# A change to a kernel

A Trainium2 kernel in raw Bass. Each change is traced through the code before it is run; then its result is given, and at the end why.

## The inputs

From the reference program:

~~~python
D_MODEL = 2048
BATCH = 1
SEQ = 256
DEPTH = 1
N_MIXERS = 2
EPS = 1e-6
ML_HEADS = 8
ML_DQK = 128
ML_DV = 256
ML_CHUNK = 64
GATE_CAP = 15.0
SW_HEADS = 32
SW_KV_HEADS = 4
SW_HEAD_DIM = 64
SW_WINDOW = 128
SW_BLOCK = 128
D_FF = 5632
CONV_WIDTH = 3
kernel_name = "hybrid_mlstm_swa_convffn_adaln"
_drawn_inputs = setup_inputs
def setup_inputs(seed: int = 0) -> dict:
    key = jax.random.key(seed)
    ks = jax.random.split(key, 24)
    D, F = D_MODEL, D_FF
    H = ML_HEADS
    ml_in = 2 * H * ML_DQK + 2 * H * ML_DV + 2 * H
    sw_in = (SW_HEADS + 2 * SW_KV_HEADS) * SW_HEAD_DIM
    def nrm(k, shape, scale):
        return jax.random.normal(k, shape, jnp.float32) * scale
    f_bias = jnp.linspace(3.0, 6.0, H, dtype=jnp.float32)
    gate_bias = jnp.concatenate([nrm(ks[4], (H,), 0.1), f_bias + nrm(ks[5], (H,), 0.1)])
    return {
        "x": nrm(ks[0], (BATCH, SEQ, D), 1.0),
        "c": nrm(ks[1], (BATCH, D), 1.0),
        "l0_w_mod": nrm(ks[2], (D, 6 * D), 0.5 * D ** -0.5),
        "l0_b_mod": nrm(ks[3], (6 * D,), 0.01),
        "l0_w_in": nrm(ks[6], (D, ml_in), D ** -0.5),
        "l0_gate_bias": gate_bias,
        "l0_h_norm": 1.0 + nrm(ks[7], (H * ML_DV,), 0.02),
        "l0_w_out": nrm(ks[8], (H * ML_DV, D), (H * ML_DV) ** -0.5),
        "l0_w_up": nrm(ks[9], (D, 2 * F), D ** -0.5),
        "l0_conv_w": nrm(ks[10], (CONV_WIDTH, 2 * F), CONV_WIDTH ** -0.5),
        "l0_conv_b": nrm(ks[11], (2 * F,), 0.01),
        "l0_w_down": nrm(ks[12], (F, D), F ** -0.5),
        "l1_w_mod": nrm(ks[13], (D, 6 * D), 0.5 * D ** -0.5),
        "l1_b_mod": nrm(ks[14], (6 * D,), 0.01),
        "l1_w_qkv": nrm(ks[15], (D, sw_in), D ** -0.5),
        "l1_q_norm": 1.0 + nrm(ks[16], (SW_HEAD_DIM,), 0.02),
        "l1_k_norm": 1.0 + nrm(ks[17], (SW_HEAD_DIM,), 0.02),
        "l1_sinks": nrm(ks[18], (SW_HEADS,), 1.0),
        "l1_w_out": nrm(ks[19], (SW_HEADS * SW_HEAD_DIM, D), (SW_HEADS * SW_HEAD_DIM) ** -0.5),
        "l1_w_up": nrm(ks[20], (D, 2 * F), D ** -0.5),
        "l1_conv_w": nrm(ks[21], (CONV_WIDTH, 2 * F), CONV_WIDTH ** -0.5),
        "l1_conv_b": nrm(ks[22], (2 * F,), 0.01),
        "l1_w_down": nrm(ks[23], (F, D), F ** -0.5),
    }
def setup_inputs(seed=0):
    import zlib
    import numpy as np
    out = dict(_drawn_inputs(seed))
    spreads = {}
    factors = {'l0_b_mod': 4.938, 'l0_h_norm': 78.974, 'l0_conv_b': 87.613}
    for name, (base, spread) in spreads.items():
        noise = np.random.default_rng([zlib.crc32(name.encode()), seed]).standard_normal(out[name].shape)
        drawn = base * np.exp(spread * noise) if base else spread * noise
        out[name] = __import__('jax').numpy.asarray(drawn.astype(out[name].dtype))
    for name, factor in factors.items():
        out[name] = (out[name] * factor).astype(out[name].dtype)
    return out
~~~

## The kernel

This version passes the check below. Parts that the changes do not touch are left out, as marked.

~~~python
import concourse.bass as bass
from concourse import mybir
from contextlib import ExitStack
def hybrid_mlstm_convffn_adaln_kernel(nc, x_d, c_d, w_mod, b_mod, w_in, gate_bias, h_norm, w_out,
                                      w_up, conv_w, conv_b, w_down, out_d):
    f32 = mybir.dt.float32
    f32r = mybir.dt.float32r
    ALU = mybir.AluOpType
    ACT = mybir.ActivationFunctionType
    ds = bass.ds
    P = 128
    SEQ, D = x_d.shape[1], x_d.shape[2]
    TB = SEQ // P
    KT = D // P
    H = gate_bias.shape[0] // 2
    DV = h_norm.shape[0] // H
# ... lines 17 to 21 left out
    QUARTER = 512
# ... lines 23 to 25 left out
    K_FIRST = 6
    PAIRS = (K_FIRST // 2, (KT - K_FIRST) // 2)
    PASS = ([("V", j) for j in range(4)] + [("O", j) for j in range(4)]
# ... lines 29 to 31 left out
    STRIPS = len(PASS[0])
    V_PASS1 = STRIPS * PAIRS[0]
    V_VO = V_PASS1 + 4 * PAIRS[1]
    V_OUT = V_PASS1 + STRIPS * PAIRS[1]
# ... lines 36 to 43 left out
    N_UNITS = u
    F_TILE = [0, 16, 32]
    OUT_ORDER = [(0, 0), (0, 1), (0, 2), (1, 0), (1, 1), (1, 2), (0, 3), (1, 3)] \
# ... lines 47 to 57 stand in the diff
                              36, 38)] \
        + [V_OUT + f for f in (2, 4, 5, 7, 9, 10, 12, 13, 15, 17, 19, 21, 23, 26, 28)]
    assert len(MOD_SLOT) == 3 * KT
# ... lines 61 to 74 left out
    with ExitStack() as ctx:
        def sem(name):
            return ctx.enter_context(nc.semaphore(name))
        KB = 1024
        BASE = (nc.sbuf_base + 63) // 64 * 64
        def place(name, shape, offset, dt=f32):
            return nc.alloc_sbuf_tensor_at(name, shape, dt, offset=BASE + offset)
# ... lines 82 to 84 left out
        m0 = place("m0", [P, 8, 2 * M0_COLS], 0)
# ... lines 86 to 89 left out
        acc = place("acc", [P, 2, D], 80 * KB)
# ... lines 91 to 94 left out
        hm_hi, hm_lo = hm[:, :, 0, :], hm[:, :, 1, :]
        hm_full = place("hm_full", [P, KT, 2, SEQ], 120 * KB)
        xnT = hm_full[:, :, 1, :]
        mod_wide = place("mod_wide", [P, 2, D], 136 * KB)
        o_acc = place("o_acc", [P, H, TB, DV], 152 * KB)
        o_hi = place("o_hi", [P, KT * SEQ], 152 * KB, f32r)
# ... lines 101 to 105 left out
        V_END = 168 * KB + 4 * H * TB * (DV + 1)
# ... lines 107 to 111 left out
        tail = V_END + 16 * KB
# ... lines 113 to 135 left out
        ident = place("ident", [P, P], tail)
        ones = place("ones", [P, P], tail + 512)
        wg = place("wg", [P, 4, 4, 4 * H], tail + 2 * KB, f32r)
        ones_r = place("ones_r", [P, P], tail + KB, f32r)
        g1_hi = place("g1_hi", [P, QUARTER], 116 * KB, f32r)
# ... lines 141 to 146 stand in the diff
        y_tmp = place("y_tmp", [P, TB, QUARTER], tail + 2 * KB)
        cT = place("cT", [P, KT], tail + 6144)
        hnT = place("hnT", [P, KT], tail + 6208)
        cvT = place("cvT", [P, 4 * 2 * FT], tail + 6272)
        scale_p = place("scale_p", [P, KT], tail + 7680)
        shift_p = place("shift_p", [P, KT], tail + 7744)
        small = place("small", [P, 14, TB], tail + 7808)
# ... lines 154 to 156 left out
        ps = ctx.enter_context(nc.psum_tensor("ps", [P, 8, 512], f32))
        m_rows_d = nc.dram_tensor("m_rows", [H, SEQ], f32, kind="Internal").ap()
        c_in, hn_in, cv_in, gb_in = sem("c_in"), sem("hn_in"), sem("cv_in"), sem("gb_in")
        sp_began = sem("sp_began")
# ... lines 161 to 168 stand in the diff
        half_in = [sem(f"half_in{s}") for s in range(8)]
        raw_in = [sem(f"raw_in{s}") for s in range(4)]
        raw_done = sem("raw_done")
        w_hi_made = sem("w_hi_made")
# ... lines 173 to 180 left out
        colsum_done = sem("colsum_done")
        silu_c = sem("silu_c")
        params_T = sem("params_T")
        params_made = sem("params_made")
        sc_made = sem("sc_made")
# ... lines 186 to 192 left out
        y_last, z_made, diag_made, rstd_row, t_made = (sem("y_last"), sem("z_made"), sem("diag_made"),
                                                       sem("rstd_row"), sem("t_made"))
        hm_hi_made, hm_scaled, hm_made = sem("hm_hi_made"), sem("hm_scaled"), sem("hm_made")
# ... lines 196 to 225 left out
        RAW0 = 8
        SUM_BANK = (3, 0)
        def m0_adds(i):
            return (1,) if i % 2 == 0 else (0, 1)
        def m0_added(i):
            return sum(len(m0_adds(j)) for j in range(i + 1)), sum(2 - len(m0_adds(j)) for j in range(i + 1))
# ... lines 232 to 246 left out
        def strip_of(vh):
            n = int(vh >= V_PASS1)
            m, kp = divmod(vh - n * V_PASS1, PAIRS[n])
# ... lines 250 to 255 stand in the diff
                buf = v if kind == "V" else o_acc
                return [buf[:, 2 * j:2 * j + 2, t, 0:DV] for t in range(TB)]
            f = (H if kind == "Q" else 0) + 4 * j
            return [kq_rows[:, f:f + 4, t, :] for t in range(TB)]
        def bank_heads(n, m, b):
            heads = 2 if PASS[n][m - n * STRIPS][0] in "VO" else 4
# ... lines 262 to 272 left out
        def b_src(w, row, col):
            return w[ds(row, 4 * P), ds(col, QUARTER)].rearrange("(k p) n -> p k n", p=P)
        block = ctx.enter_context(nc.Block())
        @block.sync
        def _(sp):
            def load(use, src, shape_k, plus=0):
                if use < U_OUT + 3:
                    sp.wait_ge(raw_done, RAW0 + V_OUT - 6 + 2 * (use - U_OUT) + 2)
                else:
                    if use == U_OUT + 3:
                        sp.wait_ge(mod_done, 2 + MOD_WIDE)
                    sp.wait_ge(raw_done, plus * 2 + 2 * use + 2)
                sp.sem_inc(sp_began, 1)
                dst = raw[:, use % 4, :].rearrange("p (k n) -> p k n", k=shape_k)
                sp.dma_start(dst, src).then_inc(raw_in[use % 4], 16)
            def load_mod(m, tile, col, plus=0):
                k = m - MODS_ALONE
                dst, landed, _ = mod_place(k)
                if MOD_WIDE + 2 <= k < MOD_WIDE + 4:
                    sp.wait_ge(half_done, V_OUT)
                elif MOD_WIDE + 4 <= k < 3 * KT:
                    sp.wait_ge(mod_done, k - 1)
                elif k >= MOD_WIDE or k < K_THREE + 2:
                    sp.wait_ge(mod_done, k + 1)
                elif k == K_THREE + 2:
                    sp.wait_ge(raw_done, RAW0 + V_SIX)
                else:
                    sp.wait_ge(mod_done, 2 + k - 3 + 1)
                sp.sem_inc(sp_began, 1)
                sp.dma_start(dst, w_mod[mod_rows(tile), col:col + D]).then_inc(landed, 16)
            def wait_m0(i):
                added, summed = m0_added(i)
                sp.wait_ge(m0_used, added)
                sp.wait_ge(m0_summed, summed)
            def load_m0(i):
# ... lines 308 to 313 stand in the diff
            def load_m1(i):
                n, rows = i // KT, (i % KT) * P
                if i < 3:
                    sp.wait_ge(xn_made, TB)
                elif i < 6:
                    wait_m0((14, 14, 15)[i - 3])
                else:
                    sp.wait_ge(m1_used, i - 5)
                col = MOD_ORDER[n] + M0_COLS
                sp.dma_start(m1[i % 6][:], w_mod[rows:rows + P, col:col + M1_COLS])\
                  .then_inc(m1_in[i % 6], 16)
            def load_half(vh):
                n, m, kp = strip_of(vh)
                kind, j = PASS[n][m - n * STRIPS]
                col = STRIP_COL[kind] + QUARTER * j
                if vh < 8:
                    wait_m0((8, 9, 9, 10, 11, 11, 12, 13)[vh])
                elif vh < V_SIX + 6:
                    sp.wait_ge(raw_done, RAW0 + vh - 8 + 1)
                else:
                    sp.wait_ge(raw_done, RAW0 + vh - 6 + 1)
                sp.dma_start(raw_half(vh)
                             .rearrange("p (k n) -> p k n", k=2),
                             w_in[2 * kp * P:2 * (kp + 1) * P, col:col + QUARTER]
                             .rearrange("(k p) n -> p k n", p=P)).then_inc(half_in[vh % 8], 16)
            def load_due_mods(vh):
                for k in range(3 * KT):
                    if MOD_LOAD[k] == vh:
                        if k < 2:
                            sp.wait_ge(m1_used, 2 * KT)
# ... lines 344 to 347 left out
            sp.dma_start(c_rows[:], c_d[0, :].rearrange("(k p) -> k p", p=P)).then_inc(c_in, 16)
            for t in range(TB):
                sp.dma_start(x[:, t, :], x_d[0, t * P:(t + 1) * P, :]).then_inc(x_in[t], 16)
# ... lines 351 to 360 left out
            for r in range(16):
                load_due_mods(V_OUT + 2 * r)
                load_due_mods(V_OUT + 2 * r + 1)
                if r == 10:
                    sp.wait_ge(hT_ready, H)
                    for t in range(TB):
                        sp.dma_start(x[:, t, :], x_d[0, t * P:(t + 1) * P, :]).then_inc(x_in[t], 16)
# ... lines 368 to 373 left out
            def load_g2(tile, plus=0):
                sp.wait_ge(mod_done, 2 + 3 * KT + tile + plus)
                sp.sem_inc(sp_began, 1)
# ... lines 377 to 385 left out
            for r in range(4):
                sp.wait_ge(raw_done, RAW0 + V_UP + 5 + r)
# ... lines 388 to 403 left out
            with sp.Fori(0, CHUNKS[2] // 2) as i:
# ... lines 405 to 407 left out
            for q in range(4):
                for t in range(TB):
                    sp.wait_ge(x_added, 2 + 2 * (4 + q) + t + 1)
                    sp.dma_start(out_d[0, t * P:(t + 1) * P, q * QUARTER:(q + 1) * QUARTER],
                                 x[:, t, q * QUARTER:(q + 1) * QUARTER]).then_inc(out_stored, 16)
            sp.wait_ge(out_stored, 16 * 4 * TB)
        @block.gpsimd
        def _(pool):
            pool.sem_inc(raw_done, RAW0)
# ... lines 417 to 422 left out
            nc.gpsimd.affine_select(out=ident[:], in_=ident[:], compare_op=ALU.not_equal, fill=1.0,
                                    base=0, pattern=[[-1, P]], channel_multiplier=1)\
                     .then_inc(consts_made, 1)
# ... lines 426 to 431 stand in the diff
                col = MOD_ORDER[n]
                pool.dma_start(acc[0:1, n % 2, :], b_mod[col:col + D].rearrange("(a n) -> a n", a=1))\
                    .then_inc(acc_ready[n % 2], 16)
            pool.wait_ge(sq_made, TB)
            nc.gpsimd.tensor_scalar(ms, ss, 1.0 / D, EPS, ALU.mult, ALU.add).then_inc(ms_made, 1)
            pool.wait_ge(ms_made, 1)
            nc.gpsimd.tensor_tensor(rstd, ms, minus_half, ALU.pow).then_inc(rstd_made, 1)
            pool.wait_ge(colsum_done, 4)
            clear_acc(2)
            pool.wait_ge(colsum_done, 6)
            clear_acc(3)
            pool.wait_ge(consts_made, 4)
            nc.gpsimd.tensor_copy(ones_r[:], ones[:]).then_inc(ones_r_made, 1)
# ... lines 445 to 447 left out
            for n in range(4):
                for j in range(2):
# ... lines 450 to 454 left out
                    nc.gpsimd.tensor_tensor(lo, src, hi.bitcast(f32), ALU.subtract).then_inc(wg_made, 1)
# ... lines 456 to 483 left out
            def add_y(i):
                for t in range(TB):
                    pool.wait_ge(y_scaled, 4 + 2 * i + t + 1)
                    part = x[:, t, ds(i * QUARTER, QUARTER)]
                    nc.gpsimd.tensor_tensor(part, part, y_tmp[:, t, :], ALU.add).then_inc(x_added, 1)
# ... lines 489 to 493 left out
            pool.wait_ge(colsum_done, 10)
# ... lines 495 to 497 left out
            for n, tiles in enumerate(CHUNKS):
                with pool.Fori(0, tiles // 2) as i:
                    for k in range(2):
# ... lines 501 to 504 left out
                        nc.gpsimd.tensor_tensor(act_full[:, k, :], conv_gate[:, k, :],
                                                conv_val[:, k, :], ALU.mult).then_inc(prod_made, 1)
# ... lines 507 to 512 left out
        def _(act):
            def split_hi(v, plus=0):
# ... lines 515 to 520 left out
                nc.scalar.activation(w_hi[:, v % 4, :], raw_half(v), ACT.Copy).then_inc(w_hi_made, 1)
            def first_hi(c):
                act.wait_ge(half_done, V_UP + c - 3)
                if c < 4:
                    act.wait_ge(raw_in[c], 16 * ((V_UP - V_OUT) // 8 + 1))
                nc.scalar.activation(w_hi[:, c % 4, :], raw_half(V_UP + FIRST_HALVES[c]), ACT.Copy)\
                         .then_inc(w_hi_made, 1)
# ... lines 528 to 550 left out
            def modulate_hi(n, first, last):
                for k in range(first, last):
                    nc.scalar.activation(hm_hi[:, k, :], xnT[:, k, :], ACT.Identity,
                                         bias=shift_p[:, k:k + 1], scale=scale_p[:, k:k + 1])\
                             .then_inc(hm_hi_made, 1)
# ... lines 556 to 566 left out
            nc.scalar.activation(cT[:], ps[:, 0, 0:KT], ACT.Copy).then_inc(params_made, 1)
# ... lines 568 to 577 left out
            nc.scalar.activation(hnT[:], ps[:, 1, 0:KT], ACT.Copy).then_inc(params_made, 1)
            act.wait_ge(params_T, 3)
            nc.scalar.activation(cvT[:], ps[:, 2, 0:4 * 2 * FT], ACT.Copy).then_inc(params_made, 1)
            copy_xT0()
            def scale_shift(n, count, src, out, plus_one):
                act.wait_ge(colsum_done, count)
                if plus_one:
                    nc.scalar.activation(out, src, ACT.Copy, bias=1.0).then_inc(sc_made, 1)
                else:
                    nc.scalar.activation(out, src, ACT.Copy).then_inc(sc_made, 1)
# ... lines 588 to 591 left out
            def seed_strip(m):
                if m == STRIPS:
                    act.wait_ge(evac0, 2 * (STRIPS - 1))
                elif m == STRIPS + 1:
                    act.wait_ge(evac0, 2 * STRIPS)
                else:
                    act.wait_ge(evac1, 2 * (m - 1 - STRIPS))
# ... lines 599 to 607 left out
            def gates(e):
# ... lines 609 to 618 left out
                if e == -2:
# ... lines 620 to 623 left out
                    act.wait_ge(consts_made, 4)
# ... lines 625 to 637 left out
            def copy_kqT(s):
# ... lines 639 to 641 left out
                for b in range(2):
                    nc.scalar.activation(kq[:, f + 2 * b:f + 2 * b + 2, :],
                                         ps[:, b, :].rearrange("p (f t) -> p f t", f=2), ACT.Copy)\
# ... lines 645 to 652 stand in the diff
                modulate_hi(0, 2 * g, 2 * g + 2)
                if g == 1:
                    split_hi(2)
            act.wait_ge(xT_copied, KT // 2)
            for p in range(V_PASS1):
                slot_hi(p)
                if p and p % PAIRS[0] == 0:
                    store_strip(p // PAIRS[0] - 1)
                    if p // PAIRS[0] == STRIPS - 1:
                        seed_strip(STRIPS)
                if p == V_PASS1 - 2:
                    scale_shift(0, 4, ps[:, SUM_BANK[0], K_FIRST:KT], scale_p[:, K_FIRST:KT], True)
                    scale_shift(1, 6, ps[:, SUM_BANK[1], K_FIRST:KT], shift_p[:, K_FIRST:KT], False)
                    act.wait_ge(sc_made, 4)
                if p >= V_PASS1 - 2:
                    k = K_FIRST + 2 * (p - (V_PASS1 - 2))
                    modulate_hi(0, k, k + 2)
            for p in range(V_PASS1, V_VO):
                slot_hi(p)
                if p == V_PASS1:
                    store_strip(STRIPS - 1)
                    seed_strip(STRIPS + 1)
                elif (p - V_PASS1) % PAIRS[1] == 0:
                    take_strip(STRIPS + (p - V_PASS1) // PAIRS[1] - 1)
                if p - V_PASS1 in KQ_COPY:
                    copy_kqT(KQ_COPY.index(p - V_PASS1))
                k = K_FIRST + 4 + 2 * (p - V_PASS1)
# ... lines 680 to 747 left out
            def take_z(q):
# ... lines 749 to 751 left out
                for j in range(4):
                    k = 4 * q + j
                    nc.scalar.activation(xnT[:, k, :],
                                         ps[:, 2 + j // 2, (j % 2) * SEQ:(j % 2 + 1) * SEQ],
                                         ACT.Copy, scale=scale_p[:, k:k + 1]).then_inc(z_made, 1)
            for f in range(33):
# ... lines 758 to 761 left out
                else:
                    first_hi(f - 29)
                if f == 32:
                    squares(3, 1)
                    take_z(3)
                    scale_shift(4, 12, ps[:, 1, 0:SUMS_AT[1]], shift_p[:, 0:SUMS_AT[1]], False)
                    act.wait_ge(sc_made, 6)
                if f == 0:
                    take_strip(2 * STRIPS - 1)
                attend(V_OUT + f - V_VO)
                if f == 13:
                    scale_shift(3, 10, ps[:, 1, 0:KT], scale_p[:], True)
                    act.wait_ge(sc_made, 5)
# ... lines 775 to 779 left out
                if f == 18:
                    nc.scalar.preload_act_table_set("silu_and_others")
            for k in range(KT):
                act.wait_ge(t_made, k + 1)
                nc.scalar.activation(hm_hi[:, k, :], xnT[:, k, :], ACT.Identity,
                                     bias=shift_p[:, k:k + 1]).then_inc(hm_hi_made, 1)
# ... lines 786 to 792 stand in the diff
            def take_y(n, q):
                if n:
                    act.wait_ge(y_seeded, 2 * (4 * (n - 1) + q) + 2)
                for t in range(TB):
                    nc.scalar.activation(y_acc[:, t, q * QUARTER:(q + 1) * QUARTER],
                                         ps[:, 2 * (q % 2) + t, :], ACT.Copy).then_inc(y_taken, 1)
            def seed_y(n, q):
# ... lines 800 to 804 left out
                for t in range(TB):
                    nc.scalar.activation(ps[:, 2 * (q % 2) + t, :],
                                         y_acc[:, t, q * QUARTER:(q + 1) * QUARTER], ACT.Copy)\
                             .then_inc(y_seeded, 1)
            for r in range(4):
                act.wait_ge(half_done, V_UP + 5 + r)
# ... lines 811 to 818 left out
                split_hi(V_UP + 8 + r)
# ... lines 820 to 876 left out
        def _(dve):
            def split_lo(v, plus=0):
                if v >= 2 * N_UNITS:
                    return
                dve.wait_ge(w_hi_made, v + 1 + plus)
                nc.vector.tensor_tensor(w_lo[:, v % 4, :], raw_half(v),
                                        w_hi[:, v % 4, :].bitcast(f32), ALU.subtract)\
                         .then_inc(raw_done, 1)
            def first_lo(c):
                dve.wait_ge(w_hi_made, V_UP + c + 1)
                nc.vector.tensor_tensor(w_lo[:, c % 4, :], raw_half(V_UP + FIRST_HALVES[c]),
                                        w_hi[:, c % 4, :].bitcast(f32), ALU.subtract)\
                         .then_inc(raw_done, 1)
            def add_mod(m, tile, plus=0):
# ... lines 891 to 895 left out
                part = acc[:, chunk % 2, :]
                nc.vector.scalar_tensor_tensor(out=part, in0=src,
                                               scalar=cT[:, ds(tile, 1)], in1=part,
                                               op0=ALU.mult, op1=ALU.add).then_inc(mod_done, 1)
# ... lines 900 to 903 left out
            def add_m0(i):
                n, rt = i // 8, 2 * (i % 8)
                if rt == 0:
                    dve.wait_ge(acc_first[n], 16)
# ... lines 908 to 913 stand in the diff
                                                   op0=ALU.mult, op1=ALU.add).then_inc(m0_used, 1)
            def add_m1(i):
                n = i // KT
                dve.wait_ge(m1_in[i % 6], 16 * (i // 6 + 1))
                wait_from_1(dve, m1_used, i)
                part = acc[:, n, M0_COLS:D]
                nc.vector.scalar_tensor_tensor(out=part, in0=m1[i % 6][:],
                                               scalar=cT[:, i % KT:i % KT + 1], in1=part,
                                               op0=ALU.mult, op1=ALU.add).then_inc(m1_used, 1)
            def modulate_lo(n, first, last):
                for k in range(first, last):
                    dve.wait_ge(hm_hi_made, n * KT + k + 1)
                    nc.vector.tensor_scalar(xnT[:, k, :], xnT[:, k, :], scale_p[:, k:k + 1],
                                            shift_p[:, k:k + 1], ALU.mult, ALU.add)\
                             .then_inc(hm_scaled, 1)
                    dve.wait_ge(hm_scaled, n * KT + k + 1)
                    nc.vector.tensor_tensor(hm_lo[:, k, :], xnT[:, k, :],
                                            hm_hi[:, k, :].bitcast(f32), ALU.subtract)\
                             .then_inc(hm_made, 1)
            for n in range(2):
                nc.vector.memset(acc[:, n, :], 0.0).then_inc(acc_cleared, 1)
            nc.vector.memset(gate_b15, 0.0).then_inc(gb_scaled, 1)
            dve.wait_ge(gb_in, 32)
            dve.wait_ge(gb_scaled, 1)
            for rows in (slice(0, H), slice(F_ROW0, G_ROWS)):
# ... lines 939 to 954 stand in the diff
                if 1 <= p <= 2 * KT:
                    add_m1(p - 1)
                if p >= V_PASS1 - 2:
                    if p == V_PASS1 - 2:
                        dve.wait_ge(sc_made, 4)
                    k = K_FIRST + 2 * (p - (V_PASS1 - 2))
                    modulate_lo(0, k, k + 2)
            def gates(e):
                if e == -4:
                    dve.wait_ge(g_low, 1)
                    nc.vector.tensor_tensor(g_sum[:], g_sum[:], ps[0:G_ROWS, 2, SEQ:2 * SEQ], ALU.add)\
                             .then_inc(g_added, 1)
                    dve.wait_ge(g_added, 1)
                    nc.vector.tensor_tensor(g_sum[:], g_sum[:], ps[0:G_ROWS, 2, 0:SEQ], ALU.add)\
                             .then_inc(g_added, 1)
                if e == -1:
                    dve.wait_ge(lf_made, 1)
                    dve.wait_ge(consts_made, 4)
                    nc.vector.tensor_tensor_scan(neg_b[:], ones_row[:], neg_lf[:], 0.0, ALU.mult,
                                                 ALU.add).then_inc(b_made, 1)
                    dve.wait_ge(b_made, 1)
                    nc.vector.scalar_tensor_tensor(out=a_row[:], in0=th[0:H, :], scalar=GATE_CAP,
                                                   in1=neg_b[:], op0=ALU.mult, op1=ALU.add)\
# ... lines 978 to 991 left out
            def attend(e):
                h = head_at(e, E_SCORES + 2)
                if h is not None:
# ... lines 995 to 997 left out
                    nc.vector.scalar_tensor_tensor(out=probs[:], in0=ps[:, 1, 0:SEQ + P],
                                                   scalar=float(DK) ** -0.5, in1=weights[:],
                                                   op0=ALU.mult, op1=ALU.mult).then_inc(probs_made, 1)
# ... lines 1001 to 1021 left out
                if rest == 0 and 0 <= b < 4:
                    dve.wait_ge(g1_hi_made, b + 1)
                    nc.vector.tensor_tensor(g1_lo[:], acc[:, 0, b * QUARTER:(b + 1) * QUARTER],
                                            g1_hi[:].bitcast(f32), ALU.subtract).then_inc(g1_made, 1)
# ... lines 1026 to 1040 left out
            def scale_y(yq, unit_end):
                bank = 4 + 2 * (yq % 2)
# ... lines 1043 to 1049 left out
            def finish(q):
                part = slice(q * QUARTER, (q + 1) * QUARTER)
                dve.wait_ge(g_copied, 8)
                for t in range(TB):
# ... lines 1054 to 1060 left out
                    nc.vector.tensor_tensor(y_tmp[:, t, :], ps[:, 2 * (q % 2) + t, :], g_bc[:, part],
                                            ALU.mult).then_inc(y_scaled, 1)
# ... lines 1063 to 1065 left out
            for f in range(31):
                if f < 29:
                    split_lo(V_OUT + f + 3)
                else:
                    first_lo(f - 29)
# ... lines 1071 to 1075 left out
            last = slice(3 * QUARTER, 4 * QUARTER)
            for t in range(TB):
# ... lines 1078 to 1082 left out
                nc.vector.tensor_tensor(y_tmp[:, t, :], ps[:, 6 + t, :], g_bc[:, last], ALU.mult)\
                         .then_inc(y_scaled, 1)
                dve.wait_ge(y_scaled, 4 + 2 * (3) + t + 1)
                nc.vector.tensor_tensor(x[:, t, last], x[:, t, last], y_tmp[:, t, :], ALU.add)\
                         .then_inc(x_added, 1)
            dve.wait_ge(eps_set, 1)
            dve.wait_ge(sq_made, TB + 4 * TB)
            nc.vector.reduce_sum(ms, ss_quarter[:], mybir.AxisListType.X).then_inc(ss_summed, 1)
            dve.wait_ge(rstd_made, 2)
# ... lines 1092 to 1098 stand in the diff
                         .then_inc(t_made, 1)
            def shift_lo(k):
                if k == SUMS_AT[1]:
                    dve.wait_ge(sc_made, 7)
                dve.wait_ge(hm_hi_made, KT + k + 1)
                nc.vector.scalar_tensor_tensor(out=hm_lo[:, k, :], in0=xnT[:, k, :],
                                               scalar=shift_p[:, k:k + 1], in1=hm_hi[:, k, :].bitcast(f32),
                                               op0=ALU.add, op1=ALU.subtract).then_inc(hm_made, 1)
            dve.wait_ge(rstd_row, 1)
            dve.wait_ge(sc_made, 6)
            for k in range(KT + 2):
                if k < KT:
# ... lines 1111 to 1118 stand in the diff
                dve.wait_ge(acc_ready[1], 16 * 2)
                dve.wait_ge(mod_in[0], 16 * (MOD_USES + WIDE_LOADS + tile + 1) + 16 * plus)
                dve.wait_ge(mod_done, 2 + 3 * KT + tile + plus)
                nc.vector.scalar_tensor_tensor(out=acc[:, 1, :], in0=mod_raw[:, 0, :],
                                               scalar=cT[:, ds(tile + plus, 1)], in1=acc[:, 1, :],
                                               op0=ALU.mult, op1=ALU.add).then_inc(mod_done, 1)
            def take_up(n, r, i):
                w, total = 2 * F_TILE[n] + r, up_sum[:, r % 2, :]
                dve.wait_ge(low_taken, 4 * i + w + 1)
                nc.vector.tensor_tensor(total, ps[:, 4 + r, 0:SEQ], total, ALU.add).then_inc(up_made, 1)
            def convolve(n, r, i):
# ... lines 1130 to 1134 left out
                nc.vector.scalar_tensor_tensor(out=buf[:, 1:SEQ], in0=total[:, 0:SEQ - 1],
                                               scalar=cvT[:, ds(col + 2 * FT, 1)],
                                               in1=buf[:, 1:SEQ], op0=ALU.mult, op1=ALU.add)\
                         .then_inc(tap1_made, 1)
                dve.wait_ge(tap1_made, 4 * i + w + 1)
                nc.vector.scalar_tensor_tensor(out=buf[:, 2:SEQ], in0=total[:, 0:SEQ - 2],
                                               scalar=cvT[:, ds(col, 1)],
                                               in1=buf[:, 2:SEQ], op0=ALU.mult, op1=ALU.add)\
# ... lines 1143 to 1181 left out
        def _(pe):
            mm = nc.tensor.matmul
# ... lines 1184 to 1192 left out
            def up_unit(u, w, plus=0):
# ... lines 1194 to 1196 left out
                pe.wait_ge(raw_done, RAW0 + v + 1 + plus)
# ... lines 1198 to 1202 left out
                pe.wait_ge(raw_done, RAW0 + v + 2 + plus)
# ... lines 1204 to 1208 left out
            def b_half(u, half, banks, group, groups, act_hi3, act_lo3, clear=True):
                v = 2 * u + half
                pe.wait_ge(raw_done, RAW0 + v + 1)
                for j in range(2):
# ... lines 1213 to 1216 left out
                    for t in range(TB):
# ... lines 1218 to 1220 left out
                        mm(out, s_hi, hi, start=first, stop=False, skip_group_check=True)
                        mm(out, s_hi, lo, start=False, stop=False, skip_group_check=True)
                        last = mm(out, s_lo, hi, start=False, stop=final, skip_group_check=True)
                last.then_inc(half_done, 1)
            def last_unit(u, banks, k0, act_hi3, act_lo3):
                pe.wait_ge(raw_done, RAW0 + 2 * u + 2)
                for t in range(TB):
                    out = ps[:, banks + t, :]
                    for j in range(4):
                        v, c0 = 2 * u + j // 2, (j % 2) * QUARTER
                        hi, lo = w_hi[:, v % 4, c0:c0 + QUARTER], w_lo[:, v % 4, c0:c0 + QUARTER]
                        s_hi = act_hi3[:, k0 + j, t * P:(t + 1) * P]
                        s_lo = act_lo3[:, k0 + j, t * P:(t + 1) * P]
                        mm(out, s_hi, hi, start=False, stop=False, skip_group_check=True)
                        mm(out, s_hi, lo, start=False, stop=False, skip_group_check=True)
                        last = mm(out, s_lo, hi, start=False, stop=(j == 3), skip_group_check=True)
# ... lines 1237 to 1240 left out
            def in_half(vh):
                n, m, kp = strip_of(vh)
                bank = strip_banks(m)
                first, final = (0, 2 * PAIRS[0] - 1) if n == 0 else (2 * PAIRS[0], KT - 1)
                if 2 * kp == first and m >= 2:
                    if n == 0:
# ... lines 1247 to 1257 stand in the diff
                        out = ps[:, bank + t, :]
                        s_hi = hm_hi[:, k, t * P:(t + 1) * P]
                        s_lo = hm_lo[:, k, t * P:(t + 1) * P]
                        mm(out, s_hi, hi, start=(k == 0), stop=False, skip_group_check=True)
                        mm(out, s_hi, lo, start=False, stop=False, skip_group_check=True)
                        last = mm(out, s_lo, hi, start=False, stop=(k == final),
                                  skip_group_check=True)
# ... lines 1265 to 1276 left out
            def column_sums(n, bank, first, last_k, start=True):
                for k in range(first, last_k):
                    last = mm(ps[:, bank, k:k + 1], acc[:, n % 2, k * P:(k + 1) * P],
                              ones[:, 0:1], start=start, stop=True, skip_group_check=not start)
                last.then_inc(colsum_done, 1)
            def wide_sums(n, bank, at, first, last_k):
                for k in range(first, last_k):
# ... lines 1284 to 1291 stand in the diff
                        for t in range(TB):
                            k = 2 * g + j
                            last = nc.tensor.transpose(
                                ps[:, 4 + g % 4, j * SEQ + t * P:j * SEQ + (t + 1) * P],
                                xn0[:, t, k * P:(k + 1) * P], ident[:])
                    last.then_inc(xT_ready, 1)
# ... lines 1298 to 1303 stand in the diff
            for j in range(4):
                last = nc.tensor.transpose(ps[:, 2, j * 2 * FT:(j + 1) * 2 * FT], cv_rows[:, j, :],
                                           ident[0:2 * FT, 0:2 * FT])
            last.then_inc(params_T, 1)
            def sum_m0(i):
# ... lines 1309 to 1327 stand in the diff
                    pe.wait_ge(hm_made, KT)
                    pe.wait_ge(params_made, 3)
                for k in range(k0, k0 + 2):
                    c0 = k // 4 * 4 * F_ROW0 + k % 4 * H
                    both = hm[:, k, :, :].rearrange("p a t -> p (a t)")
                    last = mm(ps[0:2 * F_ROW0 + G_ROWS, 2, :],
# ... lines 1334 to 1338 left out
            for p in range(V_PASS1):
                in_half(p)
                for n, at in ((0, 24), (1, V_PASS1 - 3)):
                    if p == at:
                        pe.wait_ge(m1_used, KT * (n + 1))
                        pe.wait_ge(sc_made, 2)
                        column_sums(n, SUM_BANK[n], K_FIRST, K_FIRST + 5)
                    elif p == at + 1:
                        column_sums(n, SUM_BANK[n], K_FIRST + 5, KT)
            for p in range(V_PASS1, V_VO):
                in_half(p)
                if p - V_PASS1 in KQ_TURN:
                    if p - V_PASS1 == KQ_TURN[0]:
                        pe.wait_ge(sc_made, 4)
# ... lines 1353 to 1355 left out
            def attend(e):
                if e == 2:
                    pe.wait_ge(em_made, 1)
                    pe.wait_ge(a_made, 1)
                    pe.wait_ge(sc_made, 4)
# ... lines 1361 to 1391 left out
                if rest == 0 and 0 <= b < 4:
# ... lines 1393 to 1396 left out
                    mm(ps[:, 1, :], ones_r[:], g1_lo[:], start=False, stop=True).then_inc(g_summed, 1)
# ... lines 1398 to 1414 left out
            def transpose_quarter(q):
                pe.wait_ge(x_added, 2 + 2 * q + 2)
                if q:
                    pe.wait_ge(z_made, 4 * q)
# ... lines 1419 to 1427 left out
            for r in range(16):
                q, g = OUT_ORDER[r]
                if g == 0:
                    if q < 2:
                        pe.wait_ge(evac1, 2 * (STRIPS - 1 + q))
# ... lines 1433 to 1438 left out
                for half in range(2):
# ... lines 1440 to 1443 left out
                    if 4 <= r < 6:
# ... lines 1445 to 1448 left out
                        column_sums(3, 1, k, k + 4)
            pe.wait_ge(mod_done, 2 + 3 * KT)
            pe.wait_ge(sc_made, 5)
            wide_sums(4, 1, 0, 0, SUMS_AT[0])
            transpose_quarter(3)
            wide_sums(4, 1, SUMS_AT[0], *SUMS_AT)
            pe.wait_ge(diag_made, 2)
            pe.wait_ge(o_made, 2 * H)
# ... lines 1457 to 1467 stand in the diff
                    if k == 0:
                        pe.wait_ge(hm_hi_made, KT + 1)
                        for part in range(2):
                            if part == 1:
                                pe.wait_ge(hm_made, KT + 1)
                            for r in range(2):
                                mm(ps[:, 4 + r, part * SEQ:(part + 1) * SEQ], w_hi[:, r, 0:P],
                                   hm[:, 0, part, :], start=(part == 0), stop=False,
                                   skip_group_check=True)
# ... lines 1477 to 1479 left out
                    pe.wait_ge(hm_made, KT + k + 1)
                    for r in range(2):
                        up_hi(r, c + r, k)
                    for r in range(2):
                        last = up_lo(r, c + r, k, stop=(k == KT - 1))
# ... lines 1485 to 1493 stand in the diff
            act_hi3 = act_hi[:].rearrange("p (k t) -> p k t", k=16)
# ... lines 1495 to 1500 stand in the diff
            unit_half(7, 3, KT // 2)
            pe.wait_ge(up_made, 1)
            for n, tiles in enumerate(CHUNKS):
# ... lines 1504 to 1507 left out
                for r in range(tiles):
# ... lines 1509 to 1521 left out
                    if n == 2 and r == 0:
# ... lines 1523 to 1525 left out
                        for b in range(4):
                            part = slice(b * QUARTER, (b + 1) * QUARTER)
# ... lines 1528 to 1549 left out
~~~

## The check

Each version is built for the chip and then run in the instruction-level simulator with its race detector on. The run must end, and the outputs must be finite and agree with the reference within bounds. A version can fail by a data race, a semaphore race, a deadlock, NaN or inf, wrong values, a read of memory that it has not written, or a refusal by the build. The simulator fills memory that was never written with NaN and refuses most reads of bytes that still belong to an earlier tile. The race detector takes semaphore waits and drains, with what follows from them, as order. Queue order serves between TensorE's matmuls and transposes, except in the row-tile case below; on another engine it does not order a compute instruction's write after an earlier compute instruction's read, whatever the distance. It also counts as data races, when nothing orders them, two engines on one PSUM bank and 32-partition quadrant, reads included; two matmuls from different row tiles of one tiling mode into one bank and quadrant; and two Pool instructions in which different Q7 cores both read or both write the same 16 partitions, the cores being counted from each operand's start partition. A wait on an engine's compute instruction covers its earlier compute instructions. Most reads of SBUF or PSUM bytes last written under another tensor's name are refused, padding included.

## Change 1, to the kernel above

~~~diff
--- before.py
+++ after.py
@@ -47,11 +47,12 @@
         + [(q, g) for q in (2, 3) for g in range(4)]
     PAIR0 = F_TILE
     V_UP = 2 * U_UP[0]
-    SUMS_AT = (7, 13)
+    SUMS_AT = (7, 11)
     FIRST_HALVES = [2 * r for r in range(4)] + [2 * r + 1 for r in range(4)]
     C_SH1, C_SC1, C_G1, C_SH2, C_SC2, C_G2 = (D * n for n in range(6))
     MOD_ORDER = [C_SC1, C_SH1, C_G1, C_SC2, C_SH2, C_G2]
     M0_COLS, M1_COLS = K_FIRST * P, (KT - K_FIRST) * P
+    WIDE = 64
     MODS_ALONE = 2 * KT
     MOD_SLOT = [V_PASS1 + p for p in (5, 7, 8, 10, 12, 13, 15, 17, 18)] \
         + [V_VO + e for e in (0, 1, 3, 4, 6, 8, 9, 11, 13, 14, 16, 18, 19, 21, 23, 24, 26, 28, 29, 31, 33, 34,
@@ -141,6 +142,9 @@
         g1_lo = place("g1_lo", [P, QUARTER], 118 * KB, f32r)
         g2_hi = place("g2_hi", [P, D], 32 * KB, f32r)
         g2_lo = place("g2_lo", [P, D], 40 * KB, f32r)
+        hm_first = place("hm_first", [P, 2, SEQ], tail + 2 * KB)
+        still = place("still", [P, 2 * P], tail + KB)
+        c_wide = place("c_wide", [P, KT // 4, WIDE], V_END)
         wg_raw = place("wg_raw", [P, KT, 2 * H], tail + 5 * KB)
         m_row = place("m_row", [H, SEQ], tail + 5 * KB)
         ones_row = place("ones_row", [H, SEQ], tail + 4 * KB)
@@ -161,8 +165,10 @@
         x_in = [sem(f"x_in{t}") for t in range(TB)]
         wg_in = sem("wg_in")
         consts_made = sem("consts_made")
+        still_made, c_wide_made = sem("still_made"), sem("c_wide_made")
         pool_step = sem("pool_step")
         m0_in = [sem(f"m0_in{s}") for s in range(8)]
+        m0_last = sem("m0_last")
         m0_used, m0_summed = sem("m0_used"), sem("m0_summed")
         m1_in = [sem(f"m1_in{s}") for s in range(6)]
         m1_used = sem("m1_used")
@@ -250,6 +256,8 @@
             return n, n * STRIPS + m, n * PAIRS[0] + kp
         def strip_banks(m):
             return 4 + 2 * (m % 2)
+        def first_sums(n):
+            return ps[:, SUM_BANK[n], :].rearrange("p (k c) -> p k c", c=WIDE)[:, 0:K_FIRST, 0]
         def strip_sums(n, m):
             kind, j = PASS[n][m - n * STRIPS]
             if kind in "VO":
@@ -308,6 +316,13 @@
                 n, rows = i // 8, 2 * (i % 8) * P
                 if i >= 8:
                     wait_m0(i - 8)
+                if i == 15:
+                    for j in range(2):
+                        sp.dma_start(m0[:, i % 8, j * M0_COLS:(j + 1) * M0_COLS],
+                                     w_mod[rows + j * P:rows + (j + 1) * P,
+                                           MOD_ORDER[n]:MOD_ORDER[n] + M0_COLS])\
+                          .then_inc(m0_last if j else m0_in[i % 8], 16)
+                    return
                 sp.dma_start(m0[:, i % 8, :].rearrange("p (j n) -> p j n", j=2),
                              w_mod[rows:rows + 2 * P, MOD_ORDER[n]:MOD_ORDER[n] + M0_COLS]
                              .rearrange("(j p) n -> p j n", p=P)).then_inc(m0_in[i % 8], 16)
@@ -426,6 +441,7 @@
             nc.gpsimd.memset(ones[:], 1.0).then_inc(consts_made, 1)
             nc.gpsimd.memset(ones_row[:], 1.0).then_inc(consts_made, 1)
             nc.gpsimd.memset(minus_half, -0.5).then_inc(consts_made, 1)
+            nc.gpsimd.memset(still[:], 1.0).then_inc(still_made, 1)
             def clear_acc(n):
                 nc.gpsimd.memset(acc[:, n % 2, :], 0.0).then_inc(acc_cleared, 1)
                 pool.wait_ge(acc_cleared, n + 1)
@@ -645,8 +661,8 @@
                              .then_inc(kqT_copied, 1)
             split_hi(0)
             split_hi(1)
-            scale_shift(0, 1, ps[:, SUM_BANK[0], 0:K_FIRST], scale_p[:, 0:K_FIRST], True)
-            scale_shift(1, 2, ps[:, SUM_BANK[1], 0:K_FIRST], shift_p[:, 0:K_FIRST], False)
+            scale_shift(0, 1, first_sums(0), scale_p[:, 0:K_FIRST], True)
+            scale_shift(1, 2, first_sums(1), shift_p[:, 0:K_FIRST], False)
             act.wait_ge(sc_made, 2)
             act.wait_ge(xT_copied, K_FIRST // 2)
             for g in range(K_FIRST // 2):
@@ -786,7 +802,7 @@
                 if k in (9, 10):
                     first_hi(k - 5)
                 if k == 8:
-                    scale_shift(4, 13, ps[:, 2, 0:KT - SUMS_AT[1]], shift_p[:, SUMS_AT[1]:KT], False)
+                    scale_shift(4, 13, ps[:, 7, 0:KT - SUMS_AT[1]], shift_p[:, SUMS_AT[1]:KT], False)
                     act.wait_ge(sc_made, 7)
             first_hi(6)
             first_hi(7)
@@ -908,6 +924,8 @@
                 dve.wait_ge(m0_in[i % 8], 16 * (n + 1))
                 part = acc[:, n, 0:M0_COLS]
                 for j in m0_adds(i):
+                    if i == 15 and j == 1:
+                        dve.wait_ge(m0_last, 16)
                     wait_from_1(dve, m0_used, m0_added(i - 1)[0] + m0_adds(i).index(j))
                     nc.vector.scalar_tensor_tensor(out=part, in0=m0[:, i % 8, j * M0_COLS:(j + 1) * M0_COLS],
                                                    scalar=cT[:, rt + j:rt + j + 1], in1=part,
@@ -939,16 +957,27 @@
                 nc.vector.tensor_scalar(gate_b15[rows, :], gate_b[rows, :], 1.0 / GATE_CAP, None, ALU.mult)\
                          .then_inc(gb_scaled, 1)
             dve.wait_ge(params_made, 1)
+            dve.wait_ge(consts_made, 4)
+            for j in range(KT // 4):
+                nc.vector.tensor_scalar(c_wide[:, j, :], ones[:, 0:WIDE], cT[:, 4 * j:4 * j + 1], None,
+                                        ALU.mult).then_inc(c_wide_made, 1)
             for i in range(16):
                 add_m0(i)
             split_lo(0)
-            split_lo(1)
             dve.wait_ge(sc_made, 2)
             dve.wait_ge(xT_copied, K_FIRST // 2)
-            for g in range(K_FIRST // 2):
-                modulate_lo(0, 2 * g, 2 * g + 2)
-                if g == 1:
-                    split_lo(2)
+            for k in range(2):
+                nc.vector.tensor_scalar(hm_first[:, k, :], xnT[:, k, :], scale_p[:, k:k + 1],
+                                        shift_p[:, k:k + 1], ALU.mult, ALU.add).then_inc(hm_scaled, 1)
+                dve.wait_ge(hm_scaled, k + 1)
+                dve.wait_ge(hm_hi_made, k + 1)
+                nc.vector.tensor_tensor(hm_lo[:, k, :], hm_first[:, k, :], hm_hi[:, k, :].bitcast(f32),
+                                        ALU.subtract).then_inc(hm_made, 1)
+            modulate_lo(0, 2, 3)
+            split_lo(1)
+            modulate_lo(0, 3, 4)
+            split_lo(2)
+            modulate_lo(0, 4, K_FIRST)
             dve.wait_ge(xT_copied, KT // 2)
             for p in range(V_PASS1):
                 split_lo(p + 3)
@@ -1092,7 +1121,6 @@
             for t in range(TB):
                 nc.vector.tensor_scalar(rstd_diag[:, t, :], ident[:], rstd[:, t:t + 1], None, ALU.mult)\
                          .then_inc(diag_made, 1)
-            first_lo(2)
             def normalise(k):
                 dve.wait_ge(z_made, k + 1)
                 nc.vector.tensor_tensor(xnT[:, k, :], xnT[:, k, :], ps[:, 0, 0:SEQ], ALU.mult)\
@@ -1111,8 +1139,9 @@
                     normalise(k)
                 if k >= 2:
                     shift_lo(k - 2)
-                if k in (4, 10, 11):
-                    first_lo({4: 3, 10: 4, 11: 5}[k])
+                if k == KT // 2 + 1:
+                    for c in range(2, 6):
+                        first_lo(c)
             first_lo(6)
             first_lo(7)
             def add_g2(tile, plus):
@@ -1247,11 +1276,11 @@
                         pe.wait_ge(evac0, 2 * (m - 1))
                     else:
                         pe.wait_ge(seeded, 2 * (m - STRIPS + 1))
-                if m % STRIPS == 0:
-                    pe.wait_ge(hm_made, 2 * kp + 2)
                 pe.wait_ge(raw_done, RAW0 + vh + 1)
                 for i in range(2):
                     k = 2 * kp + i
+                    if m % STRIPS == 0:
+                        pe.wait_ge(hm_made, k + 1)
                     hi = w_hi[:, vh % 4, i * QUARTER:(i + 1) * QUARTER]
                     lo = w_lo[:, vh % 4, i * QUARTER:(i + 1) * QUARTER]
                     for t in range(TB):
@@ -1284,8 +1313,12 @@
                     last = mm(ps[:, bank, at + k - first:at + k - first + P],
                               acc[:, n % 2, k * P:(k + 1) * P], ones[:], start=True, stop=True)
                 last.then_inc(colsum_done, 1)
+            def keep_clock(n, bank):
+                for _ in range(n):
+                    mm(ps[:, bank, 0:2 * P], still[:, 0:P], still[:], start=True, stop=True)
             def transpose_x0():
                 pe.wait_ge(xn_made, TB)
+                pe.wait_ge(params_made, 3)
                 for g in range(KT // 2):
                     wait_from_1(pe, xT_copied, g - 3)
                     for j in range(2):
@@ -1298,6 +1331,8 @@
             pe.wait_ge(consts_made, 4)
             pe.wait_ge(silu_c, 1)
             nc.tensor.transpose(ps[:, 0, 0:KT], c_rows[:], ident[0:KT, 0:KT]).then_inc(params_T, 1)
+            pe.wait_ge(still_made, 1)
+            keep_clock(9, 7)
             pe.wait_ge(hn_in, 16)
             nc.tensor.transpose(ps[:, 1, 0:KT], hn_rows[:], ident[0:KT, 0:KT]).then_inc(params_T, 1)
             pe.wait_ge(cv_in, 32)
@@ -1309,19 +1344,29 @@
                 n, rt = i // 8, 2 * (i % 8)
                 pe.wait_ge(m0_in[i % 8], 16 * (n + 1))
                 for k in range(K_FIRST):
-                    last = mm(ps[:, SUM_BANK[n], k:k + 1], m0[:, i % 8, k * P:(k + 1) * P],
-                              cT[:, rt:rt + 1], start=(rt == 0 and k == 0), stop=False,
+                    last = mm(ps[:, SUM_BANK[n], k * WIDE:(k + 1) * WIDE], m0[:, i % 8, k * P:(k + 1) * P],
+                              c_wide[:, rt // 4, :], start=(rt == 0 and k == 0), stop=False,
                               skip_group_check=True)
                 last.then_inc(m0_summed, 1)
-            pe.wait_ge(params_made, 1)
+            def add_first_sums(n):
+                pe.wait_ge(m0_used, m0_added(8 * n + 7)[0])
+                for k in range(K_FIRST):
+                    last = mm(ps[:, SUM_BANK[n], k * WIDE:(k + 1) * WIDE],
+                              acc[:, n % 2, k * P:(k + 1) * P], ones[:, 0:WIDE], start=False, stop=True,
+                              skip_group_check=True)
+                last.then_inc(colsum_done, 1)
+            pe.wait_ge(c_wide_made, KT // 4)
             sum_m0(0)
+            keep_clock(1, 7)
             sum_m0(2)
             transpose_x0()
             for n in range(2):
                 for i in range(8 * n + (0 if n else 4), 8 * n + 8, 2):
                     sum_m0(i)
-                pe.wait_ge(m0_used, m0_added(8 * n + 7)[0])
-                column_sums(n, SUM_BANK[n], 0, K_FIRST, start=False)
+                    if i > 8:
+                        keep_clock(2 if i == 14 else 1, 2)
+                add_first_sums(n)
+            keep_clock(1, 2)
             def gate_sums(k0):
                 if k0 == 0:
                     pe.wait_ge(wg_made, 8)
@@ -1457,11 +1502,9 @@
             for t in range(TB):
                 last = mm(ps[:, 0, t * P:(t + 1) * P], ones[:], rstd_diag[:, t, :], start=True, stop=True)
             last.then_inc(rstd_row, 1)
-            pe.wait_ge(z_made, KT)
-            wide_sums(4, 2, 0, SUMS_AT[1], KT)
-            for _ in range(3):
-                mm(ps[:, 5, :], o_hi[:, 0:P], o_hi[:, 0:QUARTER], start=True, stop=True)
             pe.wait_ge(y_scaled, 4 + 8)
+            wide_sums(4, 7, 0, SUMS_AT[1], KT)
+            mm(ps[:, 6, :], o_hi[:, 0:P], o_hi[:, 0:QUARTER], start=True, stop=True)
             def two_units(c, k0):
                 pe.wait_ge(raw_done, RAW0 + V_UP + c + 2)
                 for k in range(k0, k0 + KT // 2):
@@ -1485,9 +1528,10 @@
                         if k == k0 + KT // 2 - 1:
                             last.then_inc(half_done, 1)
             def unit_half(c, r, k0):
-                pe.wait_ge(raw_done, RAW0 + V_UP + c + 1)
+                pe.wait_ge(w_hi_made, V_UP + c + 1)
                 for k in range(k0, k0 + KT // 2):
                     up_hi(r, c, k)
+                pe.wait_ge(raw_done, RAW0 + V_UP + c + 1)
                 for k in range(k0, k0 + KT // 2):
                     last = up_lo(r, c, k, stop=(k == KT - 1))
                 last.then_inc(half_done, 1)
@@ -1495,6 +1539,7 @@
             act_lo3 = act_lo[:].rearrange("p (k t) -> p k t", k=16)
             two_units(0, 0)
             unit_half(2, 2, 0)
+            pe.wait_ge(sc_made, 7)
             unit_half(3, 3, 0)
             two_units(4, KT // 2)
             unit_half(6, 2, KT // 2)
~~~

### Trace

1. Hunks in order.
- `SUMS_AT` becomes (7, 11); `WIDE = 64`.
- New tensors: `hm_first` (tail+2 KB, 2048 B), `still` (tail+1 KB, 1024 B), `c_wide` (V_END, 4*64*4 = 1024 B).
- New semaphores: `still_made`, `c_wide_made`, `m0_last`.
- `first_sums(n)`: six columns, 64 apart, of bank 3 or 0.
- `load_m0(15)` becomes two DMAs.
- Pool memsets `still`.
- ACT reads `first_sums`, and takes the last shift columns from bank 7 instead of 2.
- DVE waits for `m0_last`, makes `c_wide`, uses `hm_first` for k = 0, 1, and moves `split_lo(1)`.
- DVE drops the early `first_lo(2)` and gathers `first_lo(2..5)` at k = 9.
- PE: per-k `hm_made` wait, `keep_clock`, a `params_made` 3 wait, wide m0 sums, bank 7 sums, dummy matmul to bank 6, `w_hi_made` wait in `unit_half`, `sc_made` 7 wait.

2. `load_m0(15)`. Both DMAs follow `wait_m0(7)`. The first brings `m0_in[7]` to 32, the second `m0_last` to 16. DVE's `m0_adds(15)` is (0, 1): j = 0 waits for 32, j = 1 also for `m0_last`. PE sums even i only, so it never reads slot 7. Each transfer has its own count.

3. `c_wide`. DVE waits `params_made` 1 and `consts_made` 4 (affine_select, `ones`, `ones_row`, `minus_half`), then writes cT columns 0, 4, 8, 12. PE waits `c_wide_made` 4. For i = 0, 2, 4, 6, rt = 0, 4, 8, 12 and rt//4 = 0, 1, 2, 3, which matches. Who else owns V_END during this phase stands in left-out lines; nothing is charged.

4. Sums in banks 3 and 0. Six ranges of 64 end at column 384, inside 512. Only rt = 0, k = 0 has start; it clears the bits, so k = 1..5 overwrite first and add later. `add_first_sums(0)` waits `m0_used` 12 (four even loads give 4, four odd give 8). ACT reads column 0 of each range. Does the later `column_sums` over columns 6..15 destroy unread sums? PE waits `sc_made` 2 before it, and ACT increments that with the reads.

5. `keep_clock`. `still_made` 1 precedes the first use. Bank 7 has only PE users until the x transposes. Bank 2 held the `cv_rows` transpose that ACT reads; `pe.wait_ge(params_made, 3)` in `transpose_x0` stands before the first bank 2 use. `ones_r` shares the first 512 B of `still`: Pool writes it after `colsum_done` 6, an increment that PE makes after all `keep_clock` matmuls. Ordered.

6. `hm_first`. `xnT` and `hm_lo` share bytes. For k = 0 DVE writes `hm_first[0]`, waits `hm_scaled` 1 and `hm_hi_made` 1, then writes `hm_lo[0]`; ACT's read and its own read of xnT are both complete. k = 1 is alike with 2 and 2. `modulate_lo(0, 2, 3)` then waits `hm_hi_made` 3 and `hm_scaled` 3, and the counts continue. The `wg` writes over the same bytes come after `colsum_done` 6, which PE reaches after `in_half(0)` has waited `hm_made` 1 and 2. `split_lo` order stays 0, 1, 2, so `raw_done` keeps its meaning.

7. `in_half`. For p = 0 PE waits `raw_done` 9, then `hm_made` 1 and 2. DVE supplies all three without needing PE past that point. At p = 1 it needs `raw_done` 10 and `hm_made` 3, 4, again all from DVE.

8. Shift sums. `colsum_done` is 6 after pass one, 10 after four `column_sums(3, ...)`, then 11, 12, 13. Bank 1 gives columns 0..10, and bank 7 columns 0..4 for k = 11..15. Bank 7 last held the y quarter read by DVE; `y_scaled` 12 covers it. `unit_half(3, 3, 0)` goes to bank 7 if r maps to 4+r as in `take_up`; `sc_made` 7 precedes it. ACT issues that scale at the end of its k = 8 trip, before shift column 11 is used.

9. Does the gathered `first_lo(2..5)` find its w_hi halves? DVE's loop is `for k in range(KT + 2)`: `normalise(k)`, then `shift_lo(k - 2)`, then at k == KT//2 + 1 = 9, `for c in range(2, 6): first_lo(c)`. `first_lo(c)` waits `w_hi_made` V_UP + c + 1. So c = 5 requires V_UP + 6, which is the increment of ACT's `first_hi(5)`.

10. Where ACT issues it: `first_hi(0..3)` come at f = 29..32, and `if k in (9, 10): first_hi(k - 5)` gives `first_hi(4)` at k = 9 and `first_hi(5)` at k = 10. Each ACT trip opens with `act.wait_ge(t_made, k + 1)`. Trip 10 thus needs `t_made` 11.

11. `t_made` rises by one in `normalise(k)`, its only printed increment. After DVE's trip k = 9 has run `normalise(9)`, it is 10. The eleventh is `normalise(10)`, at the start of DVE's trip 10, behind `first_lo(5)` in DVE's stream.

12. By hand: DVE k = 9: `t_made` = 10; `shift_lo(7)` needs `hm_hi_made` KT + 8, supplied by ACT trip 7. `first_lo(2)` and `first_lo(3)` need V_UP + 3 and + 4, made before ACT's loop. `first_lo(4)` needs V_UP + 5: ACT trip 9 passes on `t_made` 10 and issues it once `half_done` reaches V_UP + 1. `first_lo(5)` needs V_UP + 6: ACT stands at trip 10 on `t_made` >= 11. DVE stands at `w_hi_made` >= V_UP + 6. Neither moves.

13. Can another increment release it? `w_hi_made` is raised by `split_hi`, `slot_hi` and `first_hi` on ACT itself, all later ones behind the blocked wait. The old code had `first_lo` 4 at k = 10 and 5 at k = 11; by then `normalise(10)` had run, so no cycle existed. PE cannot help, since it raises neither semaphore.

14. `unit_half`'s `w_hi_made` wait before `up_hi` and `raw_done` wait before `up_lo` fit their operands, and the bank 6 dummy follows `y_scaled` 12. These do not alter the cycle.

15. Ranking: the printed early phase holds no race, only unseen placements. The cycle between DVE's `first_lo(5)` at k = 9 and ACT's `t_made` 11 wait at k = 10 is met on every schedule. The forecast is that the run stops there.

Verdict before the run: it deadlocks (chance of passing: 3 in 100).

### Result

The version deadlocked.

~~~text
DeadlockException: Deadlock detected!
simulate(): machine quiescent with 25 timeline(s) still parked — deadlock:
  core 0 I-2080: parked on SemWait { wait: SyncWait { sync_type: semaphore, id: 176, ant_name: Some("t_made"), wait_mode: sem_ge_imm, wait_value: Some(11), wait_reg: None }, receive_overhead_ns: 8 }
  core 0 I-3763: parked on SemWait { wait: SyncWait { sync_type: semaphore, id: 143, ant_name: Some("w_hi_made"), wait_mode: sem_ge_imm, wait_value: Some(134), wait_reg: None }, receive_overhead_ns: 7 }
[cut]
~~~

## Trying a fix

Step 12 found it: `t_made` 11 is ACT's wait at trip 10, and `w_hi_made` 134, with V_UP likely 128, is DVE's in `first_lo(5)` at k = 9. Gathering the four calls one trip later puts them behind `normalise(10)`.

~~~diff
--- before.py
+++ after.py
@@ -1140,5 +1140,5 @@
                 if k >= 2:
                     shift_lo(k - 2)
-                if k == KT // 2 + 1:
+                if k == KT // 2 + 2:
                     for c in range(2, 6):
                         first_lo(c)
~~~

At k = 10 `normalise(10)` has raised `t_made` to 11, so ACT can issue `first_hi(5)`. Its `half_done` V_UP + 2 comes from `two_units(0, 0)`, which needs `hm_made` KT + 8 from `shift_lo(7)` at k = 9. The order of `raw_done` is unchanged. The remaining risk is a second fault that the deadlock hid, such as unseen owners of V_END or a later race on a bank; that weighs moderately. Chance of passing: 82 in 100.

The patched version passed the check.

The run confirms that the deadlock is gone and that the check reports no second fault; the patched version was not run on a chip. The patch cures the cycle and keeps the four calls gathered. It gives up one trip: `first_lo(2)` to `first_lo(4)` now follow `normalise(10)` and `shift_lo(8)` too, although only `first_lo(5)` had to follow `normalise(10)`, and none had to follow `shift_lo(8)`. Leaving the gather at k = 9 and calling `first_lo(5)` alone in trip 10, after `normalise(10)`, would break the same cycle; that version was not run.

## Why change 1 failed

The rule comes from the code: a wait placed ahead of the only increment that can release it, directly or through another engine, never ends. In the kernel before the change, `first_lo(5)` stood in DVE trip 11, after `normalise(10)`, and that order kept ACT moving. The Trainium skill's page on debugging hangs names an unsatisfiable set of semaphore waits as a cause, so a chip would hang too (not run).

The trace in hindsight. The forecast was right, and steps 9 to 13 decided it. The placement of `c_wide` at V_END, left open in step 3 on left-out lines, raised no objection in the simulator, since the patched version keeps it and passes. Step 8 rested on an assumed bank 4+r for `unit_half`; the patched version passes with those lines unchanged.

To carry over. When split work on one engine is gathered into an earlier loop trip, find the trip in which the partner engine issues each matching half. Check that each wait ahead of that half can be met by increments that do not themselves stand behind the gathered call, whether on the first engine or on another.
